# A change to a kernel

A Trainium2 kernel in Tile. Each change is traced through the code before it is run; then its result is given, and at the end why.

## The inputs

From the reference program:

~~~python
D_MODEL = 2048
BATCH = 1
SEQ = 512
DEPTH = 1
D_MIX = D_MODEL
D_RNN = D_MIX // 2
RNN_BLOCKS = 16
RNN_BLOCK = D_RNN // RNN_BLOCKS
CONV_WIDTH = 4
LRU_C = 8.0
MLA_HEADS = 8
QK_NOPE = 128
QK_ROPE = 64
V_HEAD = 128
D_ATT = MLA_HEADS * V_HEAD
Q_LORA = 512
KV_LORA = 512
ROPE_THETA = 10000.0
Q_BLOCK = 128
EPS = 1e-6
IN_SPLITS = (D_RNN, D_RNN, Q_LORA, KV_LORA, QK_ROPE, D_ATT)
D_IN = D_RNN + D_RNN + Q_LORA + KV_LORA + QK_ROPE + D_ATT
ADA_SCALE = 0.5
kernel_name = "hymba_rglru_mla_adaln_layer"
_drawn_inputs = setup_inputs
def setup_inputs(seed: int = 0) -> dict:
    key = jax.random.key(seed)
    ks = jax.random.split(key, 24)
    f32 = jnp.float32
    nrm = lambda k, shape, s: jax.random.normal(k, shape, f32) * s
    gain = lambda k, n: 1.0 + 0.02 * jax.random.normal(k, (DEPTH, n), f32)
    x = jax.random.normal(ks[0], (BATCH, SEQ, D_MODEL), f32)
    c = jax.random.normal(ks[1], (BATCH, D_MODEL), f32)
    offsets = jax.random.randint(ks[2], (BATCH, 1), 0, 1024, dtype=jnp.int32)
    positions = offsets + jnp.arange(SEQ, dtype=jnp.int32)[None, :]
    u = jax.random.uniform(ks[3], (DEPTH, D_RNN), f32, 0.9, 0.999)
    sl = u ** (1.0 / LRU_C)
    lru_lambda = jnp.log(sl) - jnp.log1p(-sl)
    return {
        "x": x,
        "c": c,
        "positions": positions,
        "w_ada": nrm(ks[4], (DEPTH, D_MODEL, 3 * D_MODEL), ADA_SCALE * D_MODEL ** -0.5),
        "b_ada": nrm(ks[5], (DEPTH, 3 * D_MODEL), 0.01),
        "w_in": nrm(ks[6], (DEPTH, D_MODEL, D_IN), D_MODEL ** -0.5),
        "conv_w": nrm(ks[7], (DEPTH, CONV_WIDTH, D_RNN), CONV_WIDTH ** -0.5),
        "conv_b": nrm(ks[8], (DEPTH, D_RNN), 0.01),
        "w_rg_a": nrm(ks[9], (DEPTH, RNN_BLOCKS, RNN_BLOCK, RNN_BLOCK), RNN_BLOCK ** -0.5),
        "b_rg_a": nrm(ks[10], (DEPTH, D_RNN), 0.01),
        "w_rg_x": nrm(ks[11], (DEPTH, RNN_BLOCKS, RNN_BLOCK, RNN_BLOCK), RNN_BLOCK ** -0.5),
        "b_rg_x": nrm(ks[12], (DEPTH, D_RNN), 0.01),
        "lru_lambda": lru_lambda,
        "q_a_norm": gain(ks[13], Q_LORA),
        "w_uq": nrm(ks[14], (DEPTH, Q_LORA, MLA_HEADS * (QK_NOPE + QK_ROPE)), Q_LORA ** -0.5),
        "kv_a_norm": gain(ks[15], KV_LORA),
        "w_ukv": nrm(ks[16], (DEPTH, KV_LORA, MLA_HEADS * (QK_NOPE + V_HEAD)), KV_LORA ** -0.5),
        "q_norm_nope": gain(ks[17], QK_NOPE),
        "q_norm_rope": gain(ks[18], QK_ROPE),
        "k_norm_nope": gain(ks[19], QK_NOPE),
        "k_norm_rope": gain(ks[20], QK_ROPE),
        "w_out": nrm(ks[21], (DEPTH, D_MIX, D_MODEL), D_MIX ** -0.5),
    }
def setup_inputs(seed=0):
    import zlib
    import numpy as np
    out = dict(_drawn_inputs(seed))
    spreads = {}
    factors = {'b_ada': 5.21,
     'conv_b': 8.0,
     'b_rg_a': 200.0,
     'b_rg_x': 64.0,
     'q_a_norm': 8.0,
     'w_uq': 3.6,
     'kv_a_norm': 8.0,
     'q_norm_nope': 8.0,
     'q_norm_rope': 8.0,
     'k_norm_nope': 8.0,
     'k_norm_rope': 8.0}
    for name, (base, spread) in spreads.items():
        noise = np.random.default_rng([zlib.crc32(name.encode()), seed]).standard_normal(out[name].shape)
        drawn = base * np.exp(spread * noise) if base else spread * noise
        out[name] = __import__('jax').numpy.asarray(drawn.astype(out[name].dtype))
    for name, factor in factors.items():
        out[name] = (out[name] * factor).astype(out[name].dtype)
    return out
~~~

## The kernel

This version passes the check below. Parts that the changes do not touch are left out, as marked.

~~~python
import itertools
import math
from contextlib import ExitStack, nullcontext
import numpy as np
import concourse.bass as bass
import concourse.bacc as bacc
import concourse.tile as tile
from concourse import mybir
from concourse.bass_utils import run_bass_kernel_spmd
F32 = mybir.dt.float32
F32R = mybir.dt.float32r
BF16 = mybir.dt.bfloat16
I32 = mybir.dt.int32
AF = mybir.ActivationFunctionType
ALU = mybir.AluOpType
AX = mybir.AxisListType
P = 128
S = 512
D = 2048
NK = D // P
NT = S // P
CHUNKS = ((0, 2), (2, 2), (4, 5), (9, 7))
EPS = 1e-6
MLA_H = 8
WIDE = (3, 2, 2)
NARROW = (6, 3, 3)
NPRE = 1
NPOST = 2
NU = 20
NS = 8
NRB = 5
GROUP = (4, 2, 1, 1)
RSTEPS = {1: 4, 2: 5, 3: 6, 4: 12, 5: 14, 6: 14, 7: 15, 8: 15}
MORDER = tuple(range(8)) + tuple(range(20, 24)) + tuple(range(16, 20)) + tuple(range(8, 16)) + tuple(range(24, 32))
TK = (7, 10, 10, 10, 10)
GSTART = 20
XSTEPS = (36, 40)
P0 = 8
SETUP = (0, 2)
WARM = (6, 0)
SQ_V = (1, 3, 5, 7)
EV_V = (2, 5, 8, 17)
NACC = 6
GRATE = 1.1
BANKS = dict(u=(0, 1, 3), f=(2,), sc=(4, 5), tp=(6,), op=(6,), tq=(7,), oa=(2, 3, 0, 1, 7, 4, 5, 6))
QUOTA = (13, 6, 5, 6, 10)
MAGIC = 12582912.0
C_BADA, C_CW, C_CB, C_BA, C_BX, C_LAM, C_QA, C_KVA, NVEC = 0, 48, 80, 88, 96, 104, 112, 116, 120
R_QN, R_KN, R_QR, R_KR, R_IF, R_ID, R_MK, NROW = 0, 128, 256, 320, 384, 416, 544, 672
TWO_PI = 2.0 * math.pi
def _cut(v, q):
    return round(v / q) * q
P1C = _cut(TWO_PI, 2.0 ** -9)
P2C = _cut(TWO_PI - P1C, 2.0 ** -21)
P3C = TWO_PI - P1C - P2C
def _mod2pi(v):
    return v - round(v / TWO_PI) * TWO_PI
C20, C8 = _mod2pi(2.0 ** 20), _mod2pi(256.0)
C20H, C8H = _cut(C20, 2.0 ** -9), _cut(C8, 2.0 ** -9)
INV_FREQ = np.array([
    1.0, 0.7498942017555237, 0.5623413324356079, 0.4216965138912201,
    0.3162277638912201, 0.23713736236095428, 0.17782793939113617, 0.1333521455526352,
    0.10000000149011612, 0.07498941570520401, 0.05623412877321243, 0.04216964915394783,
    0.03162277862429619, 0.0237137358635664, 0.017782794311642647, 0.01333521492779255,
    0.009999999776482582, 0.007498942315578461, 0.005623413249850273, 0.0042169648222625256,
    0.003162277862429619, 0.0023713738191872835, 0.0017782794311642647, 0.0013335214462131262,
    0.0010000000474974513, 0.0007498941849917173, 0.000562341301701963, 0.00042169648804701865,
    0.0003162277862429619, 0.0002371373848291114, 0.00017782794020604342, 0.0001333521504420787,
], np.float32)
def body(ctx, nc, tc, a):
    V, G, A, PE, DMA = nc.vector, nc.gpsimd, nc.scalar, nc.tensor, nc.sync
    last_tab = [None]
    def act(out, in_, func, **kw):
        return A.activation(out=out, in_=in_, func=func, **kw)
    def tab(out, in_, func, **kw):
        if last_tab[0] is None:
            i = act(out, in_, func, **kw)
        else:
            with tc.issue_after(last_tab[0]):
                i = act(out, in_, func, **kw)
        last_tab[0] = i.ins if hasattr(i, "ins") else i
        return i
    def stt(out, in0, scalar, in1, op0, op1, **kw):
        return V.scalar_tensor_tensor(out=out, in0=in0, scalar=scalar, in1=in1, op0=op0, op1=op1, **kw)
    mark = [None]
    def behind():
        return tc.issue_after(mark[0]) if mark[0] is not None else nullcontext()
    def ins_of(i):
        return i.ins if hasattr(i, "ins") else i
    def ts(o, i, s1, s2, o0, o1=None):
        if s2 is None:
            return V.tensor_scalar(out=o, in0=i, scalar1=s1, scalar2=None, op0=o0)
        return V.tensor_scalar(out=o, in0=i, scalar1=s1, scalar2=s2, op0=o0, op1=o1)
    def tt(o, x, y, op):
        return V.tensor_tensor(out=o, in0=x, in1=y, op=op)
    def split(hi, lo, src):
        act(hi, src, AF.Copy)
        return tt(lo, src, hi.bitcast(F32), ALU.subtract)
    def mm(out, lhsT, rhs, start, stop, **kw):
        return PE.matmul(out=out, lhsT=lhsT, rhs=rhs, start=start, stop=stop, **kw)
    def mm3(out, wh, wl, xh, xl, start, stop, **kw):
        mm(out, wh, xh, start, False, **kw)
        mm(out, wh, xl, False, False, **kw)
        mm(out, wl, xh, False, stop, **kw)
    def cols(i):
        return slice(i * P, (i + 1) * P)
    def mm_hi(out, wh, c0, xs, start, **kw):
        for i, (xh, xl) in enumerate(xs):
            mm(out, wh[:, cols(c0 + i)], xh, start and i == 0, False, **kw)
            mm(out, wh[:, cols(c0 + i)], xl, False, False, **kw)
    def mm_lo(out, wl, c0, xs, stop, **kw):
        for i, (xh, _) in enumerate(xs):
            last = mm(out, wl[:, cols(c0 + i)], xh, False, stop and i == len(xs) - 1, **kw)
        return last
    def mm3s(out, wh, wl, xs, start, stop):
        mm_hi(out, wh, 0, xs, start)
        mm_lo(out, wl, 0, xs, stop)
    def run(gen):
        for _ in gen:
            pass
    ctx.enter_context(tc.manual_schedule(engines={mybir.EngineType.SP}))
    cst = ctx.enter_context(tc.tile_pool(name="cst", bufs=1))
    pj = ctx.enter_context(tc.tile_pool(name="pj", bufs=1))
    big = ctx.enter_context(tc.tile_pool(name="big", bufs=1))
    psp = ctx.enter_context(tc.tile_pool(name="psp", bufs=1, space=bass.MemoryType.PSUM))
    wctx = ExitStack()
    WT = ("wraw", "whi", "wlo")
    wpool = [[wctx.enter_context(tc.tile_pool(name=t, bufs=1)) for t in WT], 2 * S, WIDE]
    p1ctx = ExitStack()
    p1 = p1ctx.enter_context(tc.tile_pool(name="p1", bufs=1))
    cyc = {}
    def banks(**kinds):
        for kind, lst in kinds.items():
            cyc[kind] = itertools.cycle(lst)
    def bank(kind, name):
        return psp.tile([P, S], F32, tag=f"b{next(cyc[kind])}", name=name)
    banks(mm=(0, 1, 2, 3, 4, 5), aux=(6, 7))
    def pjt(n, dt=F32, name=None):
        return pj.tile([P, S], dt, tag=f"pj{n}", name=name or f"pj{n}")
    def bigt(n, name, dt=F32):
        return big.tile([P, 2, S], dt, tag=f"B{n}", name=name)
    raws = itertools.cycle((None, None, None, 16, 17))
    def wtile(tag, name, dt=F32R):
        pools, n, bufs = wpool
        i = WT.index(tag)
        return pools[i].tile([P, n], dt, tag=tag, name=name, bufs=bufs[i])
    def wraw():
        n = next(raws) if wpool[1] > S and extra_raw[0] else None
        return wtile("wraw", "wraw", F32) if n is None else bigt(n, "wraw").rearrange("p k s -> p (k s)")
    extra_raw = [True]
    wlast = [None]
    def wload(src, n, after=None):
        raw = wraw()
        DMA.dma_start(out=raw[:, :n], in_=src)
        hi, lo = wtile("whi", "whi"), wtile("wlo", "wlo")
        act(hi[:, :n], raw[:, :n], AF.Copy)
        with tc.issue_after(after) if after is not None else nullcontext():
            wlast[0] = ins_of(tt(lo[:, :n], raw[:, :n], hi[:, :n].bitcast(F32), ALU.subtract))
        return hi, lo
    NB = 18
    vec = cst.tile([P, NVEC], F32, name="vec")
    row = cst.tile([P, NROW], F32, name="row")
    pos_i = cst.tile([P, NT], I32, name="pos_i")
    ident = row[:, R_ID:R_ID + P]
    ones = cst.tile([P, P], F32, name="ones")
    mhalf = cst.tile([P, 8], F32, name="mhalf")
    mod = cst.tile([P, 48], F32, name="mod")
    modh = cst.tile([P, 48], F32, name="modh")
    rl = cst.tile([P, 2, 2, NT], F32, name="rl")
    qtab = cst.tile([P, 2, NT, 64], F32, name="qtab")
    ktab = pjt(33, F32, "ktab").rearrange("p (f i c) -> p f i c", f=2, i=NT)
    sp8 = cst.tile([P, 8], F32, name="sp8")
    nsp8 = cst.tile([P, 8], F32, name="nsp8")
    kst_h = cst.tile([P, S], F32R, name="kst_h")
    kst_l = cst.tile([P, S], F32R, name="kst_l")
    ccol = p1.tile([P, NK], F32, name="ccol")
    A.dma_start(out=ccol, in_=a["ccol"])
    c4i = bigt(6, "c4i").rearrange("p k s -> p (k s)")[0:4, :S + 4]
    A.dma_start(out=c4i, in_=a["c4i"])
    c4, id4 = c4i[:, :S], c4i[:, S:]
    V.memset(ones, 1.0)
    V.memset(mhalf, -0.5)
    def rsq(out, ss, scale, n):
        G.tensor_scalar(out=out, in0=ss, scalar1=scale, scalar2=EPS, op0=ALU.mult, op1=ALU.add)
        G.tensor_tensor(out=out, in0=out, in1=mhalf[:, :n], op=ALU.pow)
    cb = p1.tile([P, 4, S], F32, name="cb")
    ch, cl = (pjt(9 + i, F32R, f"c4{n}")[0:4] for i, n in enumerate("hl"))
    sel = pjt(11, F32R, "sel")[0:4].rearrange("p (q o) -> p q o", q=4)
    junk = p1.tile([P, S], BF16, name="junk")
    V.memset(junk, 1.0)
    banks(cps=(0, 1, 2, 3), mr=(4, 5), un=(6, 4, 5, 0, 1, 2, 3), aux=(7,))
    junk_ps = bank("aux", "junk_ps")
    pe_last = [None]
    def chain(f):
        with tc.issue_after(pe_last[0]) if pe_last[0] is not None else nullcontext():
            i = f()
        pe_last[0] = ins_of(i)
        return i
    def warm(n):
        for _ in range(n):
            chain(lambda: mm(junk_ps, junk[:, :P], junk, True, True))
    xt = {}
    xn = [0]
    def xslot(name):
        n = xn[0]
        xn[0] += 1
        return pjt((36, 37, 34, 35)[n % 4], F32, name)
    def xload(k, keep=False):
        xt[k] = pjt(34 + k, F32, f"x{k}") if keep else xslot(f"x{k}")
        DMA.dma_start(out=xt[k], in_=a["x"][k])
    ttr_last = [None]
    def ttr(t, cv, j, first, last):
        with behind():
            ttr_last[0] = V.tensor_tensor_reduce(
                out=t, in0=t, in1=cv, op0=ALU.mult, op1=ALU.add, scale=1.0,
                scalar=vec[:, C_BADA + j:C_BADA + j + 1] if first else modh[:, j:j + 1],
                accum_out=(mod if last else modh)[:, j:j + 1])
    def ada(j, parts=(4,)):
        t = p1.tile([P, 4, S], F32, tag="ada", name="ada", bufs=3)
        n0 = 0
        for w in parts:
            c = slice(n0, n0 + w)
            DMA.dma_start(out=t[:, c], in_=a["ada"][j][:, n0 * S:(n0 + w) * S].rearrange("p (k s) -> p k s", k=w))
            ttr(t[:, c], cb[:, c], j, n0 == 0, n0 + w == 4)
            n0 += w
            yield
    def setup_rope():
        rt = [pjt(34 + i, F32, f"rt{i}") for i in range(2)]
        tmp = lambda nm: rt["abcde".index(nm) // 4][:, cols("abcde".index(nm) % 4)]
        posf = cst.tile([P, NT], F32, name="posf")
        V.tensor_copy(out=posf, in_=pos_i)
        ang, nn, n2, xx, kk = tmp("a"), tmp("b"), tmp("c"), tmp("d"), tmp("e")
        for i in range(NT):
            ts(ang[:, i * 32:(i + 1) * 32], row[:, R_IF:R_IF + 32], posf[:, i:i + 1], None, ALU.mult)
        def rnd(o, i, s):
            ts(o, i, s, MAGIC, ALU.mult, ALU.add)
            ts(o, o, -MAGIC, None, ALU.add)
        def fma(o, i, s, o2):
            stt(o, i, s, o2, ALU.mult, ALU.add)
        rnd(nn, ang, 1.0 / 256.0)
        fma(ang, nn, -256.0, ang)
        rnd(n2, nn, 1.0 / 4096.0)
        fma(nn, n2, -4096.0, nn)
        ts(xx, n2, C20H, None, ALU.mult)
        fma(xx, nn, C8H, xx)
        rnd(kk, xx, 1.0 / TWO_PI)
        for c in (P1C, P2C, P3C):
            fma(xx, kk, -c, xx)
        fma(xx, n2, C20 - C20H, xx)
        fma(xx, nn, C8 - C8H, xx)
        rnd(kk, ang, 1.0 / TWO_PI)
        for c in (P1C, P2C, P3C):
            fma(ang, kk, -c, ang)
        tt(xx, xx, ang, ALU.add)
        rnd(kk, xx, 1.0 / TWO_PI)
        for c in (P1C, P2C, P3C):
            fma(xx, kk, -c, xx)
        ts(xx, xx, 3.1415925, -3.1415925, ALU.min, ALU.max)
        sn, cs = nn, n2
        tab(sn, xx, AF.Sin)
        tab(cs, xx, AF.Sin, scale=0.5)
        tt(cs, cs, cs, ALU.mult)
        ts(cs, cs, -2.0, 1.0, ALU.mult, ALU.add)
        sm = (128 + 64) ** -0.5
        ts(row[:, R_QN:R_QN + P], row[:, R_QN:R_QN + P], sm, None, ALU.mult)
        ts(row[:, R_QR:R_QR + 64], row[:, R_QR:R_QR + 64], sm, None, ALU.mult)
        for t, g0 in ((qtab, R_QR), (ktab, R_KR)):
            for f, sc in enumerate((cs, sn)):
                for hf in range(2):
                    gv = row[:, g0 + 32 * hf:g0 + 32 * hf + 32].rearrange("p (o c) -> p o c", o=1)
                    tt(t[:, f, :, 32 * hf:32 * hf + 32], sc.rearrange("p (i c) -> p i c", i=NT),
                       gv.broadcast_to([P, NT, 32]), ALU.mult)
    def setup_sp():
        lam = vec[:, C_LAM:C_LAM + 8]
        tmp = lambda nm: cst.tile([P, 8], F32, name="sp" + nm)
        ab, s, y, y2, acc, rc = (tmp(x) for x in "abcdef")
        act(ab, lam, AF.Abs)
        tab(s, ab, AF.Sigmoid, scale=-1.0)
        ts(rc, s, -1.0, 2.0, ALU.mult, ALU.add)
        V.reciprocal(out=rc, in_=rc)
        tt(y, s, rc, ALU.mult)
        tt(y2, y, y, ALU.mult)
        V.memset(acc, 1.0 / 17.0)
        for kx in range(7, -1, -1):
            tt(acc, acc, y2, ALU.mult)
            ts(acc, acc, 1.0 / (2 * kx + 1), None, ALU.add)
        tt(acc, acc, y, ALU.mult)
        ts(rc, lam, -1.0, 0.0, ALU.mult, ALU.max)
        ts(rc, rc, 8.0, None, ALU.mult)
        stt(sp8, acc, 16.0, rc, ALU.mult, ALU.add)
        ts(nsp8, sp8, -1.0, None, ALU.mult)
    ss8 = p1.tile([P, 8], F32, name="ss8")
    sqj, sqv = (bigt(n, "sqj").rearrange("p k s -> p (k s)") for n in (15, 14))
    def xsq(n):
        i, j = n // 2, n % 2
        t = bigt((2, 3, 8, 9, 10, 11, 12, 13)[n], "xtok").rearrange("p k s -> p (k s)")
        DMA.dma_start(out=t, in_=a["xtok"][i][:, j * 1024:(j + 1) * 1024])
        s = ss8[:, j * 4 + i:j * 4 + i + 1]
        if n in SQ_V:
            with behind():
                V.tensor_tensor_reduce(out=sqv, in0=t, in1=t, op0=ALU.mult, op1=ALU.add, scale=1.0, scalar=0.0,
                                       accum_out=s)
        else:
            act(sqj, t, AF.Square, accum_out=s)
    hh, hl = {}, {}
    KT0 = CHUNKS[0][1]
    XR, GR, QC, KVC, GA, KR = 0, 8, 16, 20, 24, 32
    wu = [pjt(24 + i, F32, "wu") for i in range(NU // 4)]
    def wu_load(n):
        DMA.dma_start(out=wu[n], in_=a["winu"][n])
    m0 = [bigt(4 + q, "m0").rearrange("p k s -> p (k s)").rearrange("p (b f) -> p b f", b=8) for q in range(2)]
    for q in range(4):
        DMA.dma_start(out=m0[q // 2][:, 4 * (q % 2):4 * (q % 2) + 4], in_=a["ada0"][:, 4 * q:4 * q + 4])
    xt[0] = pjt(30, F32, "x0")
    DMA.dma_start(out=xt[0], in_=a["x"][0])
    wu_load(0)
    DMA.dma_start(out=vec, in_=a["vec"])
    wu_load(1)
    A.dma_start(out=ident, in_=a["row"][:, R_ID:R_ID + P])
    tab(ccol, ccol, AF.Silu)
    V.tensor_copy(out=sel, in_=id4.rearrange("p (q o) -> p q o", o=1).broadcast_to([4, 4, P]))
    tab(c4, c4, AF.Silu)
    V.tensor_copy(out=ch, in_=c4)
    tt(cl, c4, ch.bitcast(F32), ALU.subtract)
    tab(p1.tile([P, 1], F32, name="sqrt0"), ones[:, 0:1], AF.Sqrt)
    warm(WARM[0])
    mr_ps, m0_ps = bank("mr", "mr_ps"), bank("mr", "m0_ps")
    for b in range(NK):
        if b and b % 4 == 0:
            warm(WARM[1])
        chain(lambda: mm(mr_ps[0:1, 0:P], ccol[:, b:b + 1], m0[b // 8][:, b % 8], b == 0, b == NK - 1))
    mrow = pjt(12, F32, "mrow")[0:1, 0:P]
    V.tensor_copy(out=mrow, in_=mr_ps[0:1, 0:P])
    chain(lambda: mm(m0_ps[:, 0:1], mrow, ones[0:1, 0:1], True, True))
    ts(vec[:, 16:32], vec[:, 16:32], 1.0, None, ALU.add)
    tt(mod[:, 16:17], m0_ps[:, 0:1], vec[:, 16:17], ALU.add)
    xs0 = pjt(31, F32, "xs0")
    mark[0] = ins_of(ts(xs0, xt[0], mod[:, 16:17], None, ALU.mult))
    cps = [bank("cps", "cb_ps") for _ in range(4)]
    def spread(r):
        for q in range(4):
            chain(lambda: mm(cps[q], sel[:, q], r, r is ch, r is cl))
    def proj_raw(n):
        ps = bank("un", "pu")
        chain(lambda: mm(ps, wu[n // 4][:, cols(n % 4)], xs0, True, True))
        with behind():
            if n in EV_V:
                V.tensor_copy(out=slot[MORDER[n]], in_=ps)
            else:
                act(slot[MORDER[n]], ps, AF.Copy)
    slot = {m: pjt(m) for m in MORDER[:NU]}
    spread(ch)
    for n in range(NU - NRB):
# ... lines 354 to 369 left out
    vx, yx, tx, rx = (p1.tile([P, NT], F32, name=n) for n in ("vx", "yx", "tx", "rx"))
# ... lines 371 to 382 left out
    next(shift0)
    h0_ = bigt(0, "h0", F32R)
    hh[0], hl[0] = h0_[:, 0], h0_[:, 1]
    i = act(hh[0], xt[0], AF.Identity, bias=mod[:, 0:1])
# ... lines 387 to 391 left out
    rb = p1.tile([P, S], F32, tag="rb", name="rb")
    with behind():
        act(rb, rb_ps, AF.Copy)
    def make_h(k):
        if 0 < k < KT0:
            yield from ada(16 + k, (2, 2))
            yield from ada(k, (2, 2))
        x, sc, sh = xt[k], mod[:, 16 + k:17 + k], mod[:, k:k + 1]
        t = bigt(k, f"h{k}", F32R)
        hh[k], hl[k] = t[:, 0], t[:, 1]
        stt(x, x, sc, rb, ALU.mult, ALU.mult)
        act(hh[k], x, AF.Identity, bias=sh)
        stt(hl[k], x, sh, hh[k].bitcast(F32), ALU.add, ALU.subtract)
    rows = [f + k for k in range(KT0, NK) for f in (16, 0)]
    tiles, loaded, summed = [], [0], [0]
    def row_load():
        j = rows[loaded[0]]
        if j >= 16:
            xload(j - 16)
        tiles.append(p1.tile([P, 4, S], F32, tag="ada", name="ada", bufs=3))
        DMA.dma_start(out=tiles[-1], in_=a["ada"][j].rearrange("p (k s) -> p k s", k=4))
        loaded[0] += 1
    def row_sums(n):
        while summed[0] < n:
            row_load()
            mark[0] = wlast[0]
            j = rows[summed[0]]
            ttr(tiles.pop(0), cb, j, True, True)
            summed[0] += 1
            if j < 16:
                run(make_h(j))
    NCH = len(CHUNKS)
    slot.update({m: pjt(m) for m in range(33) if m not in slot})
    def evac(ci, m, ps):
        if ci == 0:
            act(slot[m], ps, AF.Copy)
        else:
            tt(slot[m], ps, slot[m], ALU.add)
    def hs(ci):
        k0, kc = CHUNKS[ci]
        return [(hh[k], hl[k]) for k in range(k0, k0 + kc)]
    def normed(m, ps):
        tt(ps, slot[m], rb, ALU.mult)
    def kept(ci, m, p, raw):
        if raw:
            normed(m, p)
        elif ci:
            act(p, slot[m], AF.Copy)
    def store(ci, m, p):
        n = MORDER.index(m)
        if ci == 2 and n < NU:
            act(slot[m], p, AF.Identity, bias=b0[:, n:n + 1])
        else:
            act(slot[m], p, AF.Copy)
    def proj_group(ci, ms, src, ks, raw=False):
        kc = len(ks)
        xs = [(hh[k], hl[k]) for k in ks]
        ps = [bank("mm", "pp") for _ in ms]
        for m, p in zip(ms, ps):
            kept(ci, m, p, raw)
        kw = dict(skip_group_check=ci > 0)
        wh, wl = wload(src, len(ms) * kc * P)
        for i, p in enumerate(ps):
            mm_hi(p, wh, i * kc, xs, not ci, **kw)
        for i, m in enumerate(ms):
            mm_lo(ps[i], wl, i * kc, xs, True, **kw)
            store(ci, m, ps[i])
    def proj_stream(ci, ms, src, ks, ahead, raw=False):
        ps = [bank("mm", "pp") for _ in ms]
        for m, p in zip(ms, ps):
            kept(ci, m, p, raw)
        kw = dict(skip_group_check=ci > 0)
        tail = [None]
        for j, k in enumerate(ks):
            if not ci:
                ahead(k)
            x, end = [(hh[k], hl[k])], j == len(ks) - 1
            for n in range(len(ms) // 4):
                wh, wl = wload(src[j, n], 4 * P, None if k else mark[0])
                q = range(4 * n, 4 * n + 4)
                for i in q:
                    with tc.issue_after(tail[0]) if end and tail[0] is not None else nullcontext():
                        mm_hi(ps[i], wh, i % 4, x, not ci and j == 0, **kw)
                    if end:
                        tail[0] = ins_of(mm_lo(ps[i], wl, i % 4, x, True, **kw))
                        store(ci, ms[i], ps[i])
                if not end:
                    for i in q:
                        mm_lo(ps[i], wl, i % 4, x, False, **kw)
            if ci:
                ahead(k)
    def proj_last(n, kind, parts):
        ps = bank(kind, "pp")
        kc = CHUNKS[LC][1]
        for k0, k1 in parts:
            wh, wl = wload(a[f"win{LC}"][n, :, k0 * P:k1 * P], (k1 - k0) * P)
            mm3s(ps, wh, wl, hs(LC)[k0:k1], k0 == 0, k1 == kc)
            if k1 == kc:
                evac(LC, MORDER[n], ps)
            yield
    def proj_kr(ci):
        k0, kc = CHUNKS[ci]
        ps = bank("mm", "pk")
        raw = wraw()
        DMA.dma_start(out=raw[:, :kc * 64], in_=a[f"wkr{ci}"])
        hl_ = wtile("whi", "wkhl")
        w3 = hl_[:, :kc * P].rearrange("p (k h c) -> p k h c", k=kc, h=2)
        r3 = raw[:, :kc * 64].rearrange("p (k c) -> p k c", k=kc)
        act(w3[:, :, 0], r3, AF.Copy)
        tt(w3[:, :, 1], r3, w3[:, :, 0].bitcast(F32), ALU.subtract)
        for i, (h, l) in enumerate(hs(ci)):
            mm(ps, hl_[:, cols(i)], h, i == 0, False)
            mm(ps, hl_[:, cols(i)], l, False, i == kc - 1)
        evac(ci, KR, ps)
    NCH = len(CHUNKS)
    LC = NCH - 1
    banks(mm=(0, 1, 2, 3, 4, 5, 6, 7), sh=(4,))
    def first_ahead(k):
        if k:
            xload(k)
            run(make_h(k))
    proj_stream(0, MORDER[NU:NU + NS], a["wins0"], (0, 1), first_ahead)
    row_sums(1)
    sh_ps = bank("sh", "sh_ps")
    mm(sh_ps[:, 0:P], mod[:, 0:1].broadcast_to([P, P]), ident, True, True)
    shrow = p1.tile([P, P], F32, name="shrow")
    act(shrow, sh_ps[:, 0:P], AF.Copy)
    b0 = p1.tile([P, NU], F32, name="b0")
    for g in range((32 - NU - NS) // 4):
        proj_group(0, MORDER[NU + NS + 4 * g:NU + NS + 4 * g + 4], a["win0"][g], (0, 1))
        row_sums(2 + g)
        if not g:
            proj_kr(0)
    def bias0():
        for n0 in range(0, NU, 8):
            n1 = min(NU, n0 + 8)
            t = bigt(13 + n0 // 8, "w0t").rearrange("p k s -> p (k s)")
            DMA.dma_start(out=t[:, :(n1 - n0) * P], in_=a["w0t"][:, n0 * P:n1 * P])
            with behind():
                for n in range(n0, n1):
                    c = cols(n - n0)
                    V.tensor_tensor_reduce(out=t[:, c], in0=t[:, c], in1=shrow, op0=ALU.mult, op1=ALU.add,
                                           scale=1.0, scalar=0.0, accum_out=b0[:, n:n + 1])
            yield
    def ahead(k):
        row_sums(RSTEPS[k])
        if k >= 5:
            next(bias, None)
    bias = bias0()
    ks = tuple(range(1, sum(CHUNKS[1])))
    proj_stream(1, MORDER[:NS], a["wins1"], ks, ahead, True)
    steps = [(MORDER[NS + 2 * g:NS + 2 * g + 2], a["win1a"][g], ks, True) for g in range((NU - NS) // 2)]
    steps += [(MORDER[NU + 2 * g:NU + 2 * g + 2], a["win1"][g], ks[1:], False) for g in range((32 - NU) // 2)]
    n0, n1 = summed[0], 12
    for g, st in enumerate(steps):
        proj_group(1, *st)
        row_sums(n0 + (n1 - n0) * (g + 1) // len(steps))
        if g == len(steps) // 2:
            proj_kr(1)
    DMA.dma_start(out=row[:, :R_ID], in_=a["row"][:, :R_ID])
    DMA.dma_start(out=row[:, R_MK:], in_=a["row"][:, R_MK:])
    DMA.dma_start(out=pos_i, in_=a["pos"])
    ks = tuple(range(CHUNKS[2][0], sum(CHUNKS[2])))
    proj_stream(2, MORDER[:NS], a["wins2"], ks, ahead)
    n0, n1 = summed[0], 2 * (NK - KT0)
    for g in range(32 - NS):
        if g == 12:
            proj_kr(2)
        proj_group(2, MORDER[NS + g:NS + g + 1], a["win2"][g], ks)
        if g < 31 - NS:
            row_sums(n0 + (n1 - n0) * (g + 1) // (31 - NS))
    p1ctx.close()
    extra_raw[0] = False
    rgctx = ExitStack()
    rg = rgctx.enter_context(tc.tile_pool(name="rg", bufs=1))
    LK0 = CHUNKS[-1][0]
    FREE = list(range(LK0)) + list(range(16, NB))
    kvt = [bigt(FREE[i], f"kvt{i}", F32R) for i in range(5)]
    XC = [FREE[5 + i] for i in range(4)]
    AL = [FREE[9 + i] for i in range(2)]
    xcn, aln = [0], [0]
    def half(tags, cnt, cache, name):
        n = cnt[0]
        cnt[0] += 1
        if n % 2 == 0:
            cache[0] = bigt(tags[(n // 2) % len(tags)], name)
        return cache[0][:, n % 2]
    xcc, alc = [None], [None]
    def tmp(name):
        return rg.tile([P, S], F32, tag="t", name=name, bufs=4)
    def rg_conv(m):
        w = lambda t: vec[:, C_CW + 8 * t + m:C_CW + 8 * t + m + 1]
        x = slot[XR + m]
        xc = half(XC, xcn, xcc, "xc")
        act(xc, x, AF.Identity, scale=w(3), bias=vec[:, C_CB + m:C_CB + m + 1])
        for s in (1, 2, 3):
            stt(xc[:, s:S], x[:, 0:S - s], w(3 - s), xc[:, s:S], ALU.mult, ALU.add)
        xs = rg.tile([P, 2, S], F32R, tag="xs", name="xs", bufs=2)
        xh, xl = xs[:, 0], xs[:, 1]
        split(xh, xl, xc)
        raw = rg.tile([P, 256], F32, tag="graw", name="graw", bufs=2)
        DMA.dma_start(out=raw, in_=a["wrg"][m])
        gh = rg.tile([P, 256], F32R, tag="gh", name="gh", bufs=2)
        gl = rg.tile([P, 256], F32R, tag="gl", name="gl", bufs=2)
        split(gh, gl, raw)
        pr = bank("aux", "pr")
        mm3(pr, gh[:, 0:P], gl[:, 0:P], xh, xl, True, True)
        pi = bank("aux", "pi")
        mm3(pi, gh[:, P:2 * P], gl[:, P:2 * P], xh, xl, True, True)
        tab(x, pr, AF.Sigmoid, bias=vec[:, C_BA + m:C_BA + m + 1])
        ig = tmp("ig")
        tab(ig, pi, AF.Sigmoid, bias=vec[:, C_BX + m:C_BX + m + 1])
        tt(xc, ig, xc, ALU.mult)
        return xc
    def rg_decay(m):
        r = slot[XR + m]
        al = half(AL, aln, alc, "al")
        tab(al, r, AF.Exp, scale=nsp8[:, m:m + 1])
        tab(r, r, AF.Tanh, scale=sp8[:, m:m + 1])
        a2 = tmp("a2")
        act(a2, al, AF.Square)
        stt(r, a2, 1.0, r, ALU.add, ALU.mult)
        return al
    def rg_scan(m, xc, al):
        r = slot[XR + m]
        tt(xc, r, xc, ALU.mult)
        V.tensor_tensor_scan(out=r, data0=al, data1=xc, initial=0.0, op0=ALU.mult, op1=ALU.add)
    def lat_stat(sq0, j, src):
        if j == 0:
            act(sq0, src, AF.Square)
            return
        sq = tmp("lsq")
        act(sq, src, AF.Square)
        tt(sq0, sq0, sq, ALU.add)
        if j == 3:
            ps = bank("aux", "lps")
            for i in range(NT):
                mm(ps[:, i:i + 1], sq0[:, i * P:(i + 1) * P], ones[:, 0:1], True, True)
            return ps
    def lat_fin(ps, which):
        ss = cst.tile([P, NT], F32, name=f"ls{which}")
        V.tensor_copy(out=ss, in_=ps[:, 0:NT])
        rsq(rl[:, which, 0, :], ss, 1.0 / 512.0, NT)
        tt(rl[:, which, 1, :], rl[:, which, 0, :], rl[:, which, 0, :], ALU.mult)
    def lat_split(hi, lo, src, gcol):
        act(hi, src, AF.Copy, scale=vec[:, gcol:gcol + 1])
        stt(lo, src, vec[:, gcol:gcol + 1], hi.bitcast(F32), ALU.mult, ALU.subtract)
    kvh, kvl, qh, ql = {}, {}, {}, {}
    kvh[0], kvl[0] = kvt[0][:, 0], kvt[0][:, 1]
    kvl[1], kvl[2], kvl[3] = kvt[1][:, 0], kvt[1][:, 1], kvt[2][:, 0]
    qh[0], ql[0] = kvt[2][:, 1], kvt[3][:, 0]
    ql[1], ql[2], ql[3] = kvt[3][:, 1], kvt[4][:, 0], kvt[4][:, 1]
    def latent(m, base, which, hi, lo, gcol, cache=[None]):
        j = m - base
        if j == 0:
            cache[0] = rg.tile([P, S], F32, tag="lacc", name="lacc")
        lps = lat_stat(cache[0], j, slot[m])
        if j:
            hi[j] = pjt(m - 1, F32R, f"lat{m}")
        lat_split(hi[j], lo[j], slot[m], gcol + j)
        if j == 3:
            lat_fin(lps, which)
    def do_kr():
        tp = bank("aux", "krt")
        for i in range(NT):
            PE.transpose(tp[:, i * P:(i + 1) * P], slot[KR][:, i * P:(i + 1) * P], ident)
        t4 = tmp("kr4")
        act(t4, tp, AF.Copy)
        v4 = t4.rearrange("p (i h c) -> p i h c", i=NT, h=2)
        k_ = tmp("k_")
        k3 = k_[:, 0:256].rearrange("p (i c) -> p i c", i=NT)
        tt(k3, v4[:, :, 0], v4[:, :, 1], ALU.add)
        q3 = k_[:, 256:512].rearrange("p (i c) -> p i c", i=NT)
        act(q3, k3, AF.Square)
        sk = cst.tile([P, NT], F32, name="sk")
        V.tensor_reduce(out=sk, in_=q3, axis=AX.X, op=ALU.add)
        rsq(sk, sk, 1.0 / 64.0, NT)
        tt(k3, k3, sk.rearrange("p (i o) -> p i o", o=1).broadcast_to([P, NT, 64]), ALU.mult)
        ab = tmp("kab")
        A_ = ab[:, 0:256].rearrange("p (i c) -> p i c", i=NT)
        B_ = ab[:, 256:512].rearrange("p (i c) -> p i c", i=NT)
        tt(A_, k3, ktab[:, 0], ALU.mult)
        tt(B_, k3, ktab[:, 1], ALU.mult)
        tt(k3[:, :, 0:32], A_[:, :, 0:32], B_[:, :, 32:64], ALU.subtract)
        tt(k3[:, :, 32:64], B_[:, :, 0:32], A_[:, :, 32:64], ALU.add)
        e = tmp("ke").rearrange("p (i d c) -> p i d c", i=NT, d=2)
        for d in range(2):
            V.tensor_copy(out=e[:, :, d], in_=k3)
        tp = bank("aux", "ktp")
        for i in range(NT):
            PE.transpose(tp[:, i * P:(i + 1) * P], e[:, i].rearrange("p d c -> p (d c)"), ident)
        act(kst_h, tp, AF.Copy)
        tt(kst_l, tp, kst_h.bitcast(F32), ALU.subtract)
    yh, yl = {}, {}
    def fin_gr(m):
        yt = tmp("yt")
        tt(yt, slot[XR + m], slot[GR + m], ALU.mult)
        yh[m] = pjt(XR + m, F32R, f"yh{m}")
        yl[m] = pjt(GR + m, F32R, f"yl{m}")
        split(yh[m], yl[m], yt)
    banks(mm=(0, 1, 2, 3), aux=(4, 5, 6, 7))
    xcs, als = {}, {}
    for n, m in enumerate(MORDER[:24]):
        run(proj_last(n, "mm", ((0, 7),)))
        if n == SETUP[0]:
            setup_rope()
        if n == SETUP[1]:
            setup_sp()
        if n == 16:
            proj_kr(LC)
            do_kr()
        if n in (19, 23):
            for m in range(n - 19, n - 15):
                tab(slot[GR + m], slot[GR + m], AF.Silu)
            for m in range(n - 19, n - 15):
                fin_gr(m)
        if n in (4, 5):
            for t in (2 * n - 8, 2 * n - 7):
                xcs[t] = rg_conv(t)
        if n == 6:
            for t in range(4):
                als[t] = rg_decay(t)
        if n in (7, 12):
            for t in range(4):
                t += 4 * (n > 7)
                tab(slot[XR + t], slot[XR + t], AF.Sqrt)
        for n0, t0 in ((7, 0), (15, 4)):
            if n0 <= n < n0 + 4:
                t = t0 + n - n0
                with tc.issue_after(wlast[0]):
                    rg_scan(t, xcs[t], als[t])
        if n in (9, 10):
            for t in (2 * n - 14, 2 * n - 13):
                xcs[t] = rg_conv(t)
        if n == 11:
            for t in range(4, 8):
                als[t] = rg_decay(t)
        if KVC <= m < KVC + 4:
            latent(m, KVC, 0, kvh, kvl, C_KVA)
        if QC <= m < QC + 4:
            latent(m, QC, 1, qh, ql, C_QA)
    rgctx.close()
    wctx.close()
    wpool[:] = [[ctx.enter_context(tc.tile_pool(name=t + "n", bufs=1)) for t in WT], S, NARROW]
    p3ctx = ExitStack()
    p3 = p3ctx.enter_context(tc.tile_pool(name="p3", bufs=1))
    mask = p3.tile([P, S], F32, name="mask")
    V.memset(mask[:, :S - P], 0.0)
    act(mask[:, S - P:], row[:, R_MK:], AF.Copy)
    HT = FREE[5:]
    banks(**BANKS)
    KT, QT = HT[0:3], HT[3:6]
    grp = {}
    def produce(g):
        kT = [bigt(KT[(2 * g + d) % 3], "kT", F32R) for d in range(2)]
        vt4 = [pjt(35 + (2 * g + d) % 3, F32, "vt").rearrange("p (i c) -> p i c", i=NT) for d in range(2)]
        qT = [bigt(QT[(2 * g + d) % 3], "qT", F32R) for d in range(2)]
        qp = [p3.tile([P, S], F32R, tag=f"qp{(2 * g + d) % 3}", name="qp") for d in range(2)]
        grp[g] = (kT, qT, qp, vt4)
        def unit(name, n, xh, xl, fin):
            held = {}
            def piece(pb, u, ks, kn, ph):
                k = ks[kn]
                if k not in held:
                    held[k] = wload(a[name][g][:, k * n:(k + 1) * n], n)
                wh, wl = held[k]
                for i in range(2):
                    o, t = pb[i][:, :n], cols(2 * u + i)
                    if ph:
                        mm(o, xh[k][:, t], wl[:, :n], False, kn == 3)
                    else:
                        mm(o, xh[k][:, t], wh[:, :n], kn == 0, False)
                        mm(o, xl[k][:, t], wh[:, :n], False, False)
                if ph and u == 0 and kn < 2:
                    del held[k]
            for u in range(2):
                pb = [bank("u", "u" + name) for _ in range(2)]
                ks = (0, 1, 2, 3) if u == 0 else (3, 2, 1, 0)
                first = g == 0 and u == 0 and name == "wq"
                for kn, ph in ((0, 0), (1, 0), (0, 1), (1, 1)) if first else ((0, 0), (0, 1), (1, 0), (1, 1)):
                    piece(pb, u, ks, kn, ph)
                yield
                for kn in (2, 3):
                    for ph in range(2):
                        piece(pb, u, ks, kn, ph)
                for f in fin(pb, u):
                    next(f, None)
                    pipe.append(f)
                    prods.append(f)
                yield
        def nope(pb, u, which, grow, dst):
            kt = p3.tile([P, S], F32, tag="kt", name="kt", bufs=2)
            s = p3.tile([P, 4], F32, tag="hs", name="hs", bufs=2)
            for i in range(2):
                act(kt[:, i * 256:(i + 1) * 256], pb[i][:, 0:256], AF.Copy)
            for q in range(4):
                jk = p3.tile([P, P], BF16, tag="jk", name="jk")
                act(jk, kt[:, q * P:(q + 1) * P], AF.Square, accum_out=s[:, q:q + 1])
            s3 = s.rearrange("p (i h) -> p i h", h=2)
            rb_ = lambda f: rl[:, which, f, 2 * u:2 * u + 2].rearrange("p (i o) -> p i o", o=1).broadcast_to([P, 2, 2])
            tt(s3, s3, rb_(1), ALU.mult)
            rsq(s, s, 1.0 / P, 4)
            tt(s3, s3, rb_(0), ALU.mult)
            yield
            for q in range(4):
                c = slice(q * P, (q + 1) * P)
                stt(kt[:, c], kt[:, c], s[:, q:q + 1], row[:, grow:grow + P], ALU.mult, ALU.mult)
            tp = bank("tq", "tq")
            for d in range(2):
                for i2 in range(2):
                    q = 2 * i2 + d
                    PE.transpose(tp[:, d * 256 + i2 * P:d * 256 + (i2 + 1) * P], kt[:, q * P:(q + 1) * P], ident)
            for d in range(2):
# ... lines 805 to 808 left out
        def val(pb, u):
            for i in range(2):
                for d in range(2):
                    c0 = 256 + d * P
                    act(vt4[d][:, 2 * u + i], pb[i][:, c0:c0 + P], AF.Copy, scale=rl[:, 0, 0, 2 * u + i:2 * u + i + 1])
            yield
        def qrope(pb, u):
            if u == 0:
                qs.append(p3.tile([P, S], F32, tag="qs", name="qs"))
            for i in range(2):
                act(qs[0][:, cols(2 * u + i)], pb[i][:, 256:384], AF.Copy)
            yield
        qs = []
        def qpe():
            o = p3.tile([P, S], F32, tag="qb", name="qo")
            act(o, qs[0], AF.Square)
            s = p3.tile([P, 8], F32, tag="hs8", name="hs8")
# ... lines 826 to 834 left out
            B_ = p3.tile([P, S], F32, tag="qa", name="qB")
# ... lines 836 to 846 left out
            H = (slice(0, 64), slice(64, P))
# ... lines 848 to 851 left out
        def qfin(pb, u):
            fs = [qrope(pb, u), nope(pb, u, 1, R_QN, qT)]
            return fs + [qpe()] if u else fs
        yield from unit("wq", 384, qh, ql, qfin)
        yield from unit("wkv", 512, kvh, kvl, lambda pb, u: [nope(pb, u, 0, R_KN, kT), val(pb, u)])
    def attend(g):
        kT, qT, qp, vt4 = grp[g]
        for hd in range(2):
            h = 2 * g + hd
            PT = p3.tile([P, NT, S], F32, tag="PT", name="PT")
            def block(i):
# ... lines 863 to 870 left out
                nm = p3.tile([P, 1], F32, tag="nm", name="nm", bufs=4)
                sm = p3.tile([P, 1], F32, tag="sm", name="sm", bufs=4)
                V.tensor_tensor_reduce(out=sp[:, :n], in0=sp[:, :n], in1=mask[:, S - n:], op0=ALU.add, op1=ALU.min,
                                       scale=-1.0, scalar=3e38, accum_out=nm)
                pr = p3.tile([P, S], F32, tag="pr", name="pr", bufs=2)
# ... lines 876 to 885 left out
            def pv():
# ... lines 887 to 890 left out
                yt = p3.tile([P, S], F32, tag="yt", name="yt")
                assert GA + h in silued
                tt(yt, op, slot[GA + h], ALU.mult)
                yh[8 + h] = pjt(GA + h, F32R, f"yh{8 + h}")
                yl[8 + h] = pjt(YS[h], F32R, f"yl{8 + h}")
                (tab if h == MLA_H - 1 else act)(yh[8 + h], yt, AF.Copy)
                tt(yl[8 + h], yt, yh[8 + h].bitcast(F32), ALU.subtract)
# ... lines 898 to 907 left out
    YS = [QC + 3, KVC + 3, KR, 33, 34, KVC, KVC + 1, KVC + 2]
    ops = {}
    HV = [slice(0, S // 2), slice(S // 2, S)]
# ... lines 911 to 929 left out
    AT = list(range(LK0, 16))
    def load_c():
        for i in range(2):
            t = bigt(AT[5 + i], f"cbo{i}")
            DMA.dma_start(out=t, in_=a["c"][2 * i:2 * i + 2].rearrange("(o k) s -> o k s", o=1).broadcast_to([P, 2, S]))
            cb2.append(t)
    silued, half, half3 = set(), set(), set()
    order = list(range(NACC, NACC + 4)) + list(range(NACC)) + list(range(NACC + 4, 16))
    ring = [lambda n=n: bigt(n, "ada") for n in AT[NACC // 2:5]]
    ring.append(lambda: p3.tile([P, 2, S], F32, tag="ada3", name="ada"))
    gq, loaded, gated = [], [0], [0]
    def gload():
        j, hf = 32 + order[loaded[0] // 2], loaded[0] % 2
        t = ring[loaded[0] % len(ring)]()
        A.dma_start(out=t, in_=a["ada"][j][:, hf * 1024:(hf + 1) * 1024].rearrange("p (k s) -> p k s", k=2))
        gq.append(t)
        loaded[0] += 1
    def gate():
        j, hf = 32 + order[gated[0] // 2], gated[0] % 2
        ttr(gq.pop(0), cb2[hf], j, hf == 0, hf == 1)
        gated[0] += 1
    def gates(n):
        ready, freed = len(gq), gated[0]
        while loaded[0] < min(32, freed + len(ring)):
            gload()
        while ready and gated[0] < n:
            with tc.issue_after(wlast[0]):
                gate()
            ready -= 1
    XRT = FREE[0:5] + [KT[0], KT[1], QT[0]]
    xo, nload = {}, [0]
    def oload():
        n = nload[0]
        mp = order[2 * n] // 2
        nload[0] += 1
        xo[mp] = bigt(XRT[n], "xo")
        for d in range(2):
            DMA.dma_start(out=xo[mp][:, d], in_=a["x"][2 * mp + d])
    def paced():
        st = 0
        for n, _ in enumerate(fillers()):
            if n >= GSTART:
                gates(int(st * GRATE))
                st += 1
            if n in XSTEPS:
                oload()
            yield
    def fillers():
# ... lines 978 to 987 left out
        at = None
        for m in range(NACC):
# ... lines 990 to 997 left out
            if m % 2 == 0:
                at = bigt(AT[m // 2], "acc")
            acc[m] = at[:, m % 2]
            act(acc[m], ops[m], AF.Copy)
# ... lines 1002 to 1020 left out
    def advance():
        for g_ in list(pipe):
            try:
                next(g_)
            except StopIteration:
                pipe.remove(g_)
# ... lines 1027 to 1055 left out
    def ofin(m, ps):
        r = xo[m // 2][:, m % 2]
        for i, t in enumerate(HV if m == order[-1] else [slice(0, S)]):
            stt(r[:, t], (ps if m != order[-1] else ops[m, i])[:, t], mod[:, 32 + m:33 + m], r[:, t], ALU.mult, ALU.add)
            A.dma_start(out=a["out"][m][:, t], in_=r[:, t])
# ... lines 1061 to 1083 left out
def _layout(x, c, positions, w_ada, b_ada, w_in, conv_w, conv_b, w_rg_a, b_rg_a, w_rg_x, b_rg_x, lru_lambda,
# ... lines 1085 to 1087 left out
    d = {}
    d["x"] = con(x[0].T).reshape(NK, P, S)
    d["xtok"] = con(x[0]).reshape(NT, P, D)
    d["c"] = con(c).reshape(4, S)
    d["c4i"] = np.concatenate([d["c"], np.eye(4, dtype=f)], axis=1)
    d["ccol"] = con(c.reshape(NK, P).T)
    d["ada0"] = con(w_ada[0].reshape(NK, P, 3, D)[:, :, 1, :P].transpose(1, 0, 2))
    d["pos"] = con(positions[0].reshape(NT, P).T)
    d["ada"] = con(w_ada[0].T).reshape(48, P, D)
    w = w_in[0]
    cols = np.concatenate([w[:, 0:2048], w[:, 2048:2560], w[:, 2560:3072], w[:, 3136:4160]], axis=1)
    c4 = cols.reshape(NK, P, 32, P)
    c4 = c4[:, :, list(MORDER)]
    def groups(k0, k1, n0, n1, G):
        t = c4[k0:k1, :, n0:n1].reshape(k1 - k0, P, (n1 - n0) // G, G, P)
        return con(t.transpose(2, 1, 3, 0, 4)).reshape((n1 - n0) // G, P, G * (k1 - k0) * P)
    def pieces(k0, k1, n0, n1):
        return con(c4[k0:k1, :, n0:n1].reshape(k1 - k0, P, (n1 - n0) // 4, 4 * P).transpose(0, 2, 1, 3))
# ... lines 1106 to 1115 left out
    d["win2"] = groups(k0, k1, NS, 32, 1)
    d["win3"] = groups(CHUNKS[3][0], NK, 0, 32, 1)
    kr4 = w[:, 3072:3136].reshape(NK, P, 64)
    for ci, (k0, kc) in enumerate(CHUNKS):
        d[f"wkr{ci}"] = con(kr4[k0:k0 + kc].transpose(1, 0, 2)).reshape(P, kc * 64)
# ... lines 1121 to 1149 left out
def kernel(**inputs):
    arrays = _layout(**{k: np.asarray(v) for k, v in inputs.items()})
    nc = bacc.Bacc("TRN2", target_bir_lowering=False, num_devices=1, dynamic_dma_scratch_size=1024)
    a = {k: nc.dram_tensor("in_" + k, v.shape, mybir.dt.from_np(v.dtype), kind="ExternalInput").ap()
         for k, v in arrays.items()}
    a["out"] = nc.dram_tensor("out", (16, P, S), F32, kind="ExternalOutput").ap()
    with tile.TileContext(nc, schedule_with_timeline_sim=True) as tc:
        with ExitStack() as ctx:
            body(ctx, nc, tc, a)
    r = run_bass_kernel_spmd(nc, [{"in_" + k: v for k, v in arrays.items()}], core_ids=[0])
    o = np.asarray(r.results[0]["out"]).reshape(D, S)
    return np.ascontiguousarray(o.T).reshape(1, S, D)
~~~

## The check

Each version is built for the chip and then run in the instruction-level simulator with its race detector on. The run must end, and the outputs must be finite and agree with the reference within bounds. A version can fail by a data race, a semaphore race, a deadlock, NaN or inf, wrong values, a read of memory that it has not written, or a refusal by the build. The simulator fills memory that was never written with NaN and refuses most reads of bytes that still belong to an earlier tile. Tile gives a tile its slot at its first write; tiles of one tag take their slots in the order in which the code first writes them, while other ready work may be reordered; a deadlock over slots is found when the kernel is built.

## Change 1, to the kernel above

~~~diff
--- before.py
+++ after.py
@@ -36,7 +36,7 @@
 GSTART = 20
 XSTEPS = (36, 40)
 P0 = 8
-SETUP = (0, 2)
+SETUP = (2, 6)
 WARM = (6, 0)
 SQ_V = (1, 3, 5, 7)
 EV_V = (2, 5, 8, 17)
@@ -225,7 +225,8 @@
             n0 += w
             yield
     def setup_rope():
-        rt = [pjt(34 + i, F32, f"rt{i}") for i in range(2)]
+        t2 = bigt(NK - 1, "rt")
+        rt = [t2[:, i] for i in range(2)]
         tmp = lambda nm: rt["abcde".index(nm) // 4][:, cols("abcde".index(nm) % 4)]
         posf = cst.tile([P, NT], F32, name="posf")
         V.tensor_copy(out=posf, in_=pos_i)
@@ -557,6 +558,10 @@
     for g in range(32 - NS):
         if g == 12:
             proj_kr(2)
+        if g == SETUP[0]:
+            setup_sp()
+        if g == SETUP[1]:
+            setup_rope()
         proj_group(2, MORDER[NS + g:NS + g + 1], a["win2"][g], ks)
         if g < 31 - NS:
             row_sums(n0 + (n1 - n0) * (g + 1) // (31 - NS))
@@ -693,10 +698,6 @@
     xcs, als = {}, {}
     for n, m in enumerate(MORDER[:24]):
         run(proj_last(n, "mm", ((0, 7),)))
-        if n == SETUP[0]:
-            setup_rope()
-        if n == SETUP[1]:
-            setup_sp()
         if n == 16:
             proj_kr(LC)
             do_kr()
~~~

### Trace

1. The diff by hunk.
 - `SETUP = (0, 2)` becomes `(2, 6)`: two trip numbers.
 - `setup_rope`: the scratch moves from tags pj34 and pj35, [P, 512] each, to one `bigt(NK - 1, "rt")`, tag B15, [P, 2, 512], taken as two halves.
 - The chunk-2 group loop gains `setup_sp()` at g == 2 and `setup_rope()` at g == 6.
 - The last-chunk loop loses both calls, at n == 0 and n == 2.

2. The trip numbers. `for g in range(32 - NS)` is range(24), so g = 2 and g = 6 each occur once. The index roles swap, with SETUP[0] now selecting `setup_sp`, but both uses are rewritten together. Each function runs once, so the in-place scaling of `row[:, R_QN...]` and `row[:, R_QR...]` by `sm` also happens once.

3. Inputs of `setup_rope` at the earlier place. It reads `pos_i`, R_IF at 384:416, and the gains at 0:384. Are these loaded in time? `DMA.dma_start(out=row[:, :R_ID], ...)` covers 0:416, and `DMA.dma_start(out=pos_i, in_=a["pos"])` follows. Both stand before `proj_stream(2, ...)`, hence before trip 6. Tile tracks the DMA writes, so the DVE reads wait for them. The writer precedes the reader in the code.

4. Inputs of `setup_sp`. It reads `vec[:, C_LAM:C_LAM + 8]`, columns 104 to 111, loaded at the start by `DMA.dma_start(out=vec, in_=a["vec"])`. The later `ts(vec[:, 16:32], ...)` does not touch those columns. Outputs `sp8` and `nsp8` are first read in `rg_decay` at n == 6 of the last loop, after g == 2.

5. Is B15 free at g == 6? Printed users are `sqj` (n = 15) in the setup, the third `w0t` of `bias0` (13 + 16//8 = 15), and `h15`. The bias generator advances in `ahead` for k >= 5. Chunk 1 has ks = 1..3, so no advance; chunk 2 has ks = 4..8, giving advances at 5, 6, 7, 8. The third, at k = 7, loads and reduces the B15 tile. All of that is written before the group loop, so `w0t` precedes `rt`.

6. Does `h15` get written before `rt`? RSTEPS[8] = 15, so n0 = 15 and n1 = 28. At g = 6 `row_sums` reaches 15 + 13*7//23 = 18; at g = 21 it reaches 27; at g = 22 it reaches 28. `rows[27]` is 15, so `make_h(15)` runs at g = 22. The first-write order on B15 is `w0t`, `rt`, `h15`, with no overlap of live use.

7. Can that slot order close a cycle? `rt` waits for the `w0t` reductions, which wait for a DMA and for `mark[0]`, an earlier `lo` subtraction. `h15` waits for the last readers of `rt`: the `qtab` and `ktab` products. Those need ACT's two `Sin` calls, chained behind `setup_sp`'s `Sigmoid` and earlier `tab` calls, plus `row` and `pos_i` DMAs already ahead on SP. Every edge points to earlier code, and no new DMA enters the manually ordered SP queue. No cycle forms.

8. Are bytes of `rt` read unwritten? `ang`, `nn`, `n2`, `xx` are the four 128-column quarters of half 0; `kk` is quarter 0 of half 1. `ang` is filled by four 32-column trips; `rnd` writes `nn`, `n2` and `kk` before use; `xx` starts from `ts(xx, n2, C20H, ...)`. The three unused quarters are never read.

9. `ktab` uses pj33. Slots cover only 0..32 and x tiles cycle 36, 37, 34, 35, so the printed code puts no other pj33 tile between g == 6 and `do_kr`. pj33 returns later through YS, in the attention, after `do_kr` at n == 16. Lines 354-369 and 371-382 are left out, but lie before both placements.

10. Tags pj34 and pj35 lose a user: the next tenants follow the x tiles, whose reads are in `make_h`. Removing `rt` there takes away no data anyone reads.

11. Engines and space. DVE and ACT operands stay in SBUF with unchanged shapes; ACT's `Sin` still sees inputs clamped to ±3.1415925. The Trainium skill's ScalarE page says a missing table set gives wrong values, but that the compiler normally inserts a load before each activation that needs one. Tags and sizes do not grow: B15 already exists at 4 KiB.

12. Weighing: no fault follows. The riskiest new access is the `rt` write into B15 between `w0t` and `h15`; `make_h(15)` running only at g = 22 closes it. The forecast is a pass.

Verdict before the run: it passes the check (chance of passing: 92 in 100).

### Result

The version passed the check.

## Why change 1 passed

A near version deadlocked:

~~~text
DeadlockException: Deadlock detected!
Tile rt_1474 (needed by I-1489, InstTensorScalarPtr from kernel.py::93) is waiting for a slot of tag 'B15' of pool 'big' (bufs=1); all of that tag's slots are held by rt_1473.
Tile ada_4649 (needed by I-4650, InstDMACopy from kernel.py::944) is waiting for a slot of tag 'B12' of pool 'big' (bufs=1); all of that tag's slots are held by h12_1727.
Tile ada_4651 (needed by I-4652, InstDMACopy from kernel.py::944) is waiting for a slot of tag 'B13' of pool 'big' (bufs=1); all of that tag's slots are held by h13_1811.
[cut]
~~~

From that version to this one:

~~~diff
--- before.py
+++ after.py
@@ -226,5 +226,6 @@
             yield
     def setup_rope():
-        rt = [bigt(NK - 1, "rt")[:, i] for i in range(2)]
+        t2 = bigt(NK - 1, "rt")
+        rt = [t2[:, i] for i in range(2)]
         tmp = lambda nm: rt["abcde".index(nm) // 4][:, cols("abcde".index(nm) % 4)]
         posf = cst.tile([P, NT], F32, name="posf")
~~~

It could most easily have broken on tag B15, whose pool `big` has `bufs=1`. The printed code keeps it right with `t2 = bigt(NK - 1, "rt")` and `rt = [t2[:, i] for i in range(2)]`: one [P, 2, S] tile, two views, one slot.

The near version wrote `bigt(NK - 1, "rt")[:, i] for i in range(2)`, which makes two tiles of B15. `ang`, `nn`, `n2` and `xx` lie in the first, `kk` in the second. The first write of `kk`, in `rnd(kk, xx, 1.0 / TWO_PI)`, needs the slot, while the first tile is still read afterwards by `fma(xx, kk, -c, xx)`. It cannot be released, so the build stops. The message says this: `rt_1474` waits for B15, "held by rt_1473". Naming `rnd` as the waiting writer is likely, since the message gives only the instruction type and a helper's line. The waits of `ada_4649` and `ada_4651` on B12 and B13 are likely consequences.

The rule comes from the message and the code: in a one-slot tag, a second tile waits for the last use of the first.

The remaining B15 order also holds: `w0t`, then `rt` at g == 6, then `h15` at g == 22.

On a chip. No chip run of this version is shown, and a pass in the simulator leaves that open.

The trace in hindsight. The forecast was right. Steps 5 to 7 decided it, with step 1 supplying the key fact: one `bigt` "taken as two halves". No step asked what two tiles of B15 would do, which is the fault the near version shows. Step 5 is false as a list: "Printed users are `sqj` (n = 15) in the setup, the third `w0t`" and `h15` omits `cbo1`, since `AT[5 + i]` with i = 1 is tag 15; it comes later and changes nothing. Step 3 is too wide where it says `setup_rope` reads "the gains at 0:384": it uses 0:128 and 256:384, while `R_KN` at 128:256 is first read by `nope`; the DMA covers all of them, so nothing changes. The recounted sums stand: 18 at g = 6, 27 at g = 21, 28 at g = 22, and `rows[27]` is 15. Step 9 leaned on left-out lines only for their position. The pass agrees with step 7's finding that no slot cycle forms.

When scratch moves to a tag with `bufs=1`, count the tile calls, not the views: two tiles of that tag block each other where a later use of the first needs the second, as `fma(xx, kk, -c, xx)` does, while one tile sliced in two does not.
